# A change to a kernel

A Trainium2 kernel in Tile. Each change is traced through the code before it is run; then its result is given, and at the end why.

## The inputs

From the reference program:

~~~python
D_MODEL = 2048
BATCH = 1
SEQ = 512
DEPTH = 1
MEM_LEN = 256
EPS = 1e-6
NEG = -1e30
BIG = 1e30
NSA_HEADS = 8
NSA_KV_HEADS = 2
NSA_GROUP = NSA_HEADS // NSA_KV_HEADS
NSA_DK = 128
NSA_DV = 128
CMP_LEN = 32
CMP_STRIDE = 16
CMP_HIDDEN = 256
SEL_BLOCK = 64
SEL_TOP = 16
WINDOW = 512
NSA_QBLOCK = 64
GLA_HEADS = 4
GLA_DK = 128
GLA_DV = 256
GLA_GATE_RANK = 16
GLA_GATE_NORM = 16.0
GLA_CHUNK = 64
D_MIX = NSA_HEADS * NSA_DV + GLA_HEADS * GLA_DV
MEM_HEADS = 4
MEM_DH = 128
D_FF = -(-8 * D_MODEL // (3 * 256)) * 256
IN_SIZES = (
    NSA_HEADS * NSA_DK,
    NSA_KV_HEADS * NSA_DK, NSA_KV_HEADS * NSA_DV,
    NSA_KV_HEADS * NSA_DK, NSA_KV_HEADS * NSA_DV,
    NSA_KV_HEADS * NSA_DK, NSA_KV_HEADS * NSA_DV,
    3 * NSA_HEADS,
    GLA_HEADS * GLA_DK, GLA_HEADS * GLA_DK,
    GLA_HEADS * GLA_DV,
    GLA_GATE_RANK,
    GLA_HEADS * GLA_DV,
)
D_IN = sum(IN_SIZES)
kernel_name = 'hymba_nsa_gla_alibi_memory_block'
~~~

The reference program's inputs, by name, type and shape:

~~~text
x: float32 [1, 512, 2048]
mem: float32 [1, 256, 2048]
g_mix: float32 [1, 2048]
w_in: float32 [1, 2048, 5672]
b_nsa_gate: float32 [1, 24]
g_q: float32 [1, 128]
g_kc: float32 [1, 128]
g_ks: float32 [1, 128]
g_kw: float32 [1, 128]
pe_k: float32 [1, 32, 128]
pe_v: float32 [1, 32, 128]
w_ck1: float32 [1, 4096, 256]
w_ck2: float32 [1, 256, 128]
w_cv1: float32 [1, 4096, 256]
w_cv2: float32 [1, 256, 128]
g_nsa_out: float32 [1, 128]
w_gk2: float32 [1, 16, 512]
b_gk: float32 [1, 512]
g_gla_out: float32 [1, 256]
w_out: float32 [1, 2048, 2048]
g_cross: float32 [1, 2048]
g_mem: float32 [1, 2048]
w_cq: float32 [1, 2048, 512]
w_ck: float32 [1, 2048, 512]
w_cv: float32 [1, 2048, 512]
g_cq: float32 [1, 128]
g_ck: float32 [1, 128]
w_co: float32 [1, 512, 2048]
g_ffn: float32 [1, 2048]
w_gu: float32 [1, 2048, 11264]
w_down: float32 [1, 5632, 2048]
~~~

## The kernel

This version passes the check below. Lines that stand in the diff are not repeated here, as marked.

~~~python
import math
from contextlib import ExitStack
import numpy as np
import concourse.bass as bass
import concourse.tile as tile
from concourse import mybir
from concourse._compat import with_exitstack
F32 = mybir.dt.float32
F32R = mybir.dt.float32r
U32 = mybir.dt.uint32
AF = mybir.ActivationFunctionType
OP = mybir.AluOpType
AX = mybir.AxisListType
T = 512
D = 2048
KT = D // 128
MEM = 256
NT = T // 128
D_FF = 5632
NF = D_FF // 128
FCH = 11
FT = NF // FCH
# ... lines 23 to 31 stand in the diff
for _name, _w in (("g_mix", 16), ("g_cross", 16), ("g_mem", 16), ("g_ffn", 16), ("g_q", 1), ("g_kc", 1),
                  ("g_ks", 1), ("g_kw", 1), ("g_nsa", 1), ("g_gla", 2), ("b_gk", 4), ("g_cq", 1), ("g_ck", 1),
                  ("b_gate", 1), ("pe_k", 32), ("pe_v", 32), ("eps", 1), ("one", 1), ("valid", 4)):
    SV[_name] = (_n, _n + _w)
    _n += _w
NSV = _n
@with_exitstack
def hybrid_block(ctx: ExitStack, tc: tile.TileContext, x_t, mem_t, sv, cmat, mreset, umask, w_a, w_gate, w_b,
                 w_gk2, w_c1, w_c2, w_out, w_cq, w_ck, w_cv, w_co, w_gu, w_down, y_t):
# ... lines 41 to 52 stand in the diff
    def split(hi, lo, src, gain=None):
        if gain is None:
            S.copy(hi, src)
            V.tensor_sub(lo, src, hi)
        else:
            S.activation(hi, src, AF.Copy, scale=gain)
            V.scalar_tensor_tensor(lo, src, gain, hi, op0=OP.mult, op1=OP.subtract)
    def split_row(src, gain=None, tag="X"):
        pair = row(tag, F32R), row(tag, F32R)
        split(*pair, src, gain)
# ... lines 63 to 76 stand in the diff
            c = a % 1024
            return hi[:, c:c + n], lo[:, c:c + n]
    def mm3(ps, lhs, rhs, start, stop):
        mm(ps, lhs[0], rhs[0], start=start, stop=False)
        mm(ps, lhs[0], rhs[1], start=False, stop=False)
# ... lines 82 to 148 stand in the diff
    acc = [bank("mm") for _ in range(NT)]
    for kt in range(KT):
        if kt % 4 == 0:
            w = Weights(w_b[0, kt // 4], 2048)
        xr = row("U")
        nc.sync.dma_start(xr, x_t[:, kt, :])
        xt = split_row(xr, vec("g_mix", kt))
        xg.append(xt)
        if kt == 0:
            S.activation(ss, xr, AF.Square)
        else:
            sq = row("sq")
            S.activation(sq, xr, AF.Square)
            V.tensor_add(ss, ss, sq)
        for i in range(NT):
            mm3(acc[i], part(xt, 128 * i, 128), w(512 * (kt % 4), 512), start=kt == 0, stop=kt == KT - 1)
    rs = token_norm(ss, D)
    rc = token_norm_col(ss, D, NT)
# ... lines 167 to 184 stand in the diff
        return project(Weights(w_a[n], 2048), xg)
    ga = row("U")
    gates = pool.tile([128, NT, 24], F32, name="gates")
    ps = project(Weights(w_gate, 56 * KT), xg, m=56)
    V.tensor_mul(ga[:56], ps, rs[:56])
    sg = row("q1")
    V.tensor_scalar(sg[32:56], ga[32:56], vec("b_gate", p=slice(32, 56)), None, op0=OP.add)
    S.activation(sg[32:56], sg[32:56], AF.Exp, scale=-1.0)
    V.tensor_scalar(sg[32:56], sg[32:56], 1.0, None, op0=OP.add)
    V.reciprocal(sg[32:56], sg[32:56])
    pg = bank()
    for i in range(NT):
        PE.transpose(pg[:, 24 * i:24 * i + 24], sg[32:56, 128 * i:128 * i + 128], ident[32:56, 32:56])
    V.tensor_copy(gates, pg[:, :24 * NT].rearrange("p (i h) -> p i h", h=24))
    gcmp = gates.rearrange("p i (h b) -> p i h b", b=3)[:, :, :, 0]
    va = SV["valid"][0]
# ... lines 201 to 207 stand in the diff
        V.tensor_mul(k, ps, rs)
        return q, k
    def gla_head(h, q, k):
        c, u = row("U"), row("U")
        pz = bank()
        mm(pz, gk2[:, 128 * h:128 * h + 128], ga[:16], start=True, stop=True)
        b = vec("b_gk", h)
        t1 = row("sq")
        S.activation(t1, pz, AF.Abs, bias=b)
        S.activation(t1, t1, AF.Exp, scale=-1.0)
        S.activation(t1, t1, AF.Ln, bias=one)
        la = row("q1")
        V.tensor_scalar(la, pz, b, 0.0, op0=OP.add, op1=OP.min)
        V.tensor_sub(la, la, t1)
        V.tensor_tensor_scan(c, reset, la, 0.0, op0=OP.mult, op1=OP.add)
        e64 = sb([128, 8], "e64", 2)
        e128 = sb([128, 4], "e128", 2)
        c8 = c.rearrange("p (n s) -> p n s", s=64)
        V.tensor_copy(e64, c8[:, :, 63])
        V.tensor_sub(u.rearrange("p (n s) -> p n s", s=64), e64[:, :, None].to_broadcast([128, 8, 64]), c8)
        at = sb([128, 1280], "P", 2)
        G.memset(at[:, :512], 0.0)
        diag = at[:, :512].rearrange("p (j i) -> p j i", i=128)
        def place(n, ps):
            m = um[n // 4][:, 128 * (n % 4):128 * (n % 4) + 128][:, None, :].to_broadcast([128, NT, 128])
            V.copy_predicated(diag, m, ps.rearrange("p (j i) -> p j i", i=128))
        ps = bank()
        for j in range(NT):
            b = slice(128 * j, 128 * j + 128)
            mm(ps[:, b], k[:, b], q[:, b], start=True, stop=True)
        place(7, ps)
        def level(s, ex):
            def v(t):
                return t.rearrange("p (n t s) -> p n t s", t=2, s=s)
            V.tensor_mul(v(ex)[:, :, 0], v(k)[:, :, 0], v(ex)[:, :, 0])
            V.tensor_mul(v(ex)[:, :, 1], v(q)[:, :, 1], v(ex)[:, :, 1])
            return ex
        for n, s in enumerate(LEVELS):
            ex = row("e")
            e4 = ex.rearrange("p (n t s) -> p n t s", t=2, s=s)
            if s == 64:
                src = [u.rearrange("p (n t s) -> p n t s", t=2, s=s), c.rearrange("p (n t s) -> p n t s", t=2, s=s)]
                sign = 1.0
            else:
                c3 = c.rearrange("p (n s) -> p n s", s=2 * s)
                V.tensor_sub(ex.rearrange("p (n s) -> p n s", s=2 * s), c3,
                             c3[:, :, s - 1:s].to_broadcast([128, T // (2 * s), 2 * s]))
                src = [e4, e4]
                sign = -1.0
            S.activation(e4[:, :, 0], src[0][:, :, 0], AF.Exp, scale=sign / GATE_NORM)
            S.activation(e4[:, :, 1], src[1][:, :, 1], AF.Exp, scale=1.0 / GATE_NORM)
            qk = level(s, ex)
            ps = bank()
            for j in range(NT):
                b = slice(128 * j, 128 * j + 128)
                mm(ps[:, b], qk[:, b], qk[:, b], start=True, stop=True)
            place(n, ps)
        for s, e in ((128, e64), (256, e128)):
            half = s // 2
            ev = e.rearrange("p (n t) -> p n t", t=2)
            cv_ = c.rearrange("p (n t s) -> p n t s", t=2, s=half)[:, :, 1]
            uv_ = u.rearrange("p (n t s) -> p n t s", t=2, s=half)[:, :, 0]
            shp = [128, T // s, half]
            V.tensor_add(cv_, cv_, ev[:, :, 0:1].to_broadcast(shp))
            V.tensor_add(uv_, uv_, ev[:, :, 1:2].to_broadcast(shp))
            if s == 128:
                V.tensor_add(e128, ev[:, :, 0], ev[:, :, 1])
            ex = row("e")
            e4 = ex.rearrange("p (n t s) -> p n t s", t=2, s=s)
            S.activation(e4[:, :, 0], u.rearrange("p (n t s) -> p n t s", t=2, s=s)[:, :, 0], AF.Exp,
                         scale=1.0 / GATE_NORM)
            S.activation(e4[:, :, 1], c.rearrange("p (n t s) -> p n t s", t=2, s=s)[:, :, 1], AF.Exp,
                         scale=1.0 / GATE_NORM)
            qk = level(s, ex)
            ps = bank()
            if s == 128:
                mm(ps[:, 0:128], qk[:, 0:128], qk[:, 128:256], start=True, stop=True)
                mm(ps[:, 128:256], qk[:, 256:384], qk[:, 384:512], start=True, stop=True)
                V.tensor_copy(at[:, 512:640], ps[:, 0:128])
                V.tensor_copy(at[:, 1152:1280], ps[:, 128:256])
            else:
                mm(ps[:, 0:256], qk[:, 0:128], qk[:, 256:512], start=True, stop=True)
                mm(ps[:, 256:512], qk[:, 128:256], qk[:, 256:512], start=True, stop=True)
                V.tensor_copy(at[:, 640:1152], ps)
        return at
    def gla_out(h, at):
        off = (512, 896, 1152)
# ... lines 295 to 301 stand in the diff
                mm(o[:, 128 * j:128 * j + 128], v, at[:, 128 * j:128 * j + 128], start=j == 0, stop=j in (0, 3))
                if j < 3:
# ... lines 304 to 331 stand in the diff
            p8 = vecs[:, a:a + 8][:, :, None].to_broadcast([128, 8, 31])
            for kv in range(2):
                src = us[kv].rearrange("p (n l) -> p l n", l=16)
# ... lines 335 to 345 stand in the diff
        V.tensor_mul(h1, pre, h1)
        pt = bank()
        for m in range(2):
            PE.transpose(pt[:, 64 * m:64 * m + 64], h1[:, 128 * m:128 * m + 128], ident[:64, :64])
        ht = sb([128, 2, 64], "ht", 1)
        V.tensor_copy(ht, pt[:, :128].rearrange("p (m n) -> p m n", n=64))
        return ht
    def short_rows(n):
        us = []
        for kv in range(2):
            ps = in_tile(n + kv)
            u = row("U")
# ... lines 358 to 395 stand in the diff
        sm = sb([128, 3, NT], "sm", 2)
# ... lines 397 to 404 stand in the diff
        V.tensor_sub(pc, mn[:, 0, :][:, :, None].to_broadcast([128, NT, 32]), pc)
        S.activation(pc, pc, AF.Exp)
        V.reduce_sum(sm[:, 0, :], pc, axis=AX.X)
        ps_ = []
        for b in range(2):
            p = sb([128, 1280], "P", 2)
# ... lines 411 to 417 stand in the diff
                S.activation(pi, pi, AF.Exp, bias=mn[:, 1 + b, i:i + 1], scale=-1.0,
                             accum_out=sm[:, 1 + b, i:i + 1])
            ps_.append(p)
        cf = sb([128, 3, NT], "cf", 2)
        V.reciprocal(cf, sm)
        V.tensor_mul(cf, cf, gates[:, :, 3 * h:3 * h + 3].rearrange("p i b -> p b i"))
        V.tensor_mul(pc, pc, cf[:, 0, :][:, :, None].to_broadcast([128, NT, 32]))
# ... lines 425 to 460 stand in the diff
        nsa_head(h)
    for m in range(8):
        ps = in_tile(24 + m)
        r1, e = row("q1"), row("e")
        V.tensor_mul(r1, ps, rs)
        S.activation(e, r1, AF.Exp, scale=-1.0)
# ... lines 467 to 488 stand in the diff
            S.activation(ss, xr, AF.Square)
        else:
            sq = row("sq")
            S.activation(sq, xr, AF.Square)
            V.tensor_add(ss, ss, sq)
    mixp = [split_row(t) for t in mix]
    xs = []
    for m in range(KT):
# ... lines 497 to 504 stand in the diff
        ps = project(Weights(w_out[m], 2048), mixp)
# ... lines 506 to 527 stand in the diff
        mn = sb([128, 3, NT], "mn", 2)
        halves = []
        for a in range(2):
            s = bank()
            for i in range(2):
                mm(s[:, MEM * i:MEM * i + MEM], cq[h][:, 128 * (2 * a + i):128 * (2 * a + i) + 128], ck[h],
                   start=True, stop=True)
            p = row("e")
            V.tensor_reduce(mn[:, 0, 2 * a:2 * a + 2], s.rearrange("p (i n) -> p i n", i=2), axis=AX.X, op=OP.max,
                            negate=True)
            for i in range(2):
                j = 2 * a + i
                S.activation(p[:, MEM * i:MEM * i + MEM], s[:, MEM * i:MEM * i + MEM], AF.Exp,
                             bias=mn[:, 0, j:j + 1], scale=1.0, accum_out=sm[:, 0, j:j + 1])
            V.reciprocal(mn[:, 1, 2 * a:2 * a + 2], sm[:, 0, 2 * a:2 * a + 2])
            for i in range(2):
                j = 2 * a + i
# ... lines 545 to 551 stand in the diff
                c = MEM * (i % 2) + 128 * b
                PE.transpose(tp[:, 128 * i:128 * i + 128], halves[i // 2][:, c:c + 128], ident)
# ... lines 554 to 560 stand in the diff
        w = Weights(w_co[mq], 2048)
        for mi in range(4):
            m = 4 * mq + mi
            ps = bank("mm")
            for h in range(4):
                mm3(ps, w(512 * h + 128 * mi, 128), oc[h], start=h == 0, stop=h == 3)
            residual(m, ps, xs[m], ss)
            x2g.append(split_row(xs[m], vec("g_ffn", m)))
    rs = token_norm(ss, D)
    def gate_up(f):
        pg = project(Weights(w_gu[2 * f], 2048), x2g)
        pu = project(Weights(w_gu[2 * f + 1], 2048), x2g)
        g1, s1 = row("q1"), row("sq")
        V.tensor_mul(g1, pg, rs)
# ... lines 575 to 581 stand in the diff
            for mi in range(4):
                m = 4 * mq + mi
                ps = bank("mm")
                for f in range(FT):
                    mm3(ps, w(512 * mi + 128 * f, 128), hs[f], start=f == 0, stop=f == FT - 1)
                V.tensor_add(xs[m], ps, xs[m])
                if c == FCH - 1:
                    nc.sync.dma_start(y_t[m], xs[m])
    hs = []
    for f in range(NF):
        hs.append(gate_up(f))
        if f % FT == 0 and f:
            down(f // FT - 1, hs[f - FT:f])
    down(FCH - 1, hs[-FT:])
_OUT = (16, 128, 512)
def _a_tiles(w):
    k, n = w.shape
    return np.ascontiguousarray(w.reshape(k // 128, 128, n // 128, 128).transpose(2, 1, 0, 3)).reshape(
        n // 128, 128, k)
def _b_group(w):
    return np.ascontiguousarray(w.reshape(4, 4, 128, w.shape[1]).transpose(0, 2, 1, 3)).reshape(4, 128, -1)
# ... lines 603 to 619 stand in the diff
        um[:, a] = (j // (2 * s) == i // (2 * s)) & (j % (2 * s) < s) & (i % (2 * s) >= s)
    um[:, 7] = j == i
    return cm, reset, um.reshape(128, 1024)
def _pack(inputs):
    a = {k: np.asarray(v) for k, v in inputs.items()}
    f = np.float32
    w_in = a["w_in"][0]
    cols = {}
    o = 0
    for name, n in (("q", 1024), ("k_c", 256), ("v_c", 256), ("k_s", 256), ("v_s", 256), ("k_w", 256), ("v_w", 256),
                    ("g", 24), ("q_l", 512), ("k_l", 512), ("v_l", 1024), ("a_l", 16), ("r_l", 1024)):
        cols[name] = w_in[:, o:o + n]
        o += n
    tiles = []
    for h in range(GH):
        tiles += [cols["q_l"][:, 128 * h:128 * h + 128], cols["k_l"][:, 128 * h:128 * h + 128]]
    for name in ("k_c", "v_c", "k_s", "k_w", "q", "r_l"):
        tiles.append(cols[name])
    w_a = _a_tiles(np.concatenate(tiles, axis=1))
    wg = np.zeros((D, 56), f)
    wg[:, 0:16] = cols["a_l"]
    wg[:, 32:56] = cols["g"]
    w_gate = np.ascontiguousarray(wg.reshape(KT, 128, 56).transpose(1, 0, 2)).reshape(128, KT * 56)
    w_b = np.stack([_b_group(cols["v_l"][:, :512]), _b_group(cols["v_l"][:, 512:]),
                    _b_group(np.concatenate([cols["v_s"], cols["v_w"]], axis=1))])
    def col(v):
        return v.reshape(-1, 128).T
    sv = np.zeros((128, NSV), f)
    def put(name, v):
        s = SV[name]
        sv[:, s[0]:s[1]] = v
    for name in ("g_mix", "g_cross", "g_mem", "g_ffn", "g_q", "g_kc", "g_ks", "g_kw", "b_gk", "g_cq", "g_ck"):
        put(name, col(a[name][0]))
    put("g_nsa", col(a["g_nsa_out"][0]))
    put("g_gla", col(a["g_gla_out"][0]))
    sv[32:56, SV["b_gate"][0]] = a["b_nsa_gate"][0]
    put("pe_k", a["pe_k"][0].T)
    put("pe_v", a["pe_v"][0].T)
    put("eps", 1e-6)
    put("one", 1.0)
    put("valid", (np.arange(128)[:, None] + 128 * np.arange(4)[None, :] >= 31).astype(f))
    def c1(w):
        return np.ascontiguousarray(w.reshape(4, 8, 128, 256).transpose(0, 2, 1, 3)).reshape(4, 128, 2048)
    def c2(w):
        return w.reshape(2, 128, 128).transpose(1, 0, 2)
    gu = a["w_gu"][0]
    wgu = np.ascontiguousarray(gu.reshape(KT, 128, 2, NF, 128).transpose(3, 2, 1, 0, 4)).reshape(2 * NF, 128, 2048)
    dn = a["w_down"][0]
    wdn = np.ascontiguousarray(dn.reshape(FCH, FT, 128, 4, 4, 128).transpose(0, 3, 2, 4, 1, 5)).reshape(
        FCH, 4, 128, 2048)
    co = np.ascontiguousarray(a["w_co"][0].reshape(4, 128, 4, 512).transpose(2, 1, 0, 3)).reshape(4, 128, 2048)
    cm, reset, um = _constants()
    return {
        "x_t": np.ascontiguousarray(a["x"][0].T.reshape(KT, 128, T).transpose(1, 0, 2)),
        "mem_t": np.ascontiguousarray(a["mem"][0].T.reshape(KT, 128, MEM).transpose(1, 0, 2)).reshape(128, KT * MEM),
        "sv": sv, "cmat": cm, "mreset": reset, "umask": um, "w_a": w_a, "w_gate": w_gate, "w_b": w_b,
        "w_gk2": np.ascontiguousarray(a["w_gk2"][0]),
        "w_c1": np.stack([c1(a["w_ck1"][0]), c1(a["w_cv1"][0])]),
        "w_c2": np.ascontiguousarray(np.stack([c2(a["w_ck2"][0]), c2(a["w_cv2"][0])], axis=1)),
        "w_out": _a_tiles(a["w_out"][0]), "w_cq": _a_tiles(a["w_cq"][0]), "w_ck": _a_tiles(a["w_ck"][0]),
        "w_cv": _b_group(a["w_cv"][0]), "w_co": co, "w_gu": wgu, "w_down": wdn,
    }
def kernel(**inputs):
    import concourse.bacc as bacc
    from concourse.bass_utils import run_bass_kernel_spmd
    arrays = _pack(inputs)
    nc = bacc.Bacc("TRN2", target_bir_lowering=False, num_devices=1)
    args = [nc.dram_tensor(k, v.shape, mybir.dt.from_np(v.dtype), kind="ExternalInput").ap()
            for k, v in arrays.items()]
    args.append(nc.dram_tensor("out_0_dram", _OUT, F32, kind="ExternalOutput").ap())
    with tile.TileContext(nc) as tc:
        hybrid_block(tc, *args)
    r = run_bass_kernel_spmd(nc, [arrays], core_ids=[0])
    y = r.results[0]["out_0_dram"].reshape(D, T)
    return np.ascontiguousarray(y.T).reshape(1, T, D)
~~~

## The check

Each version is built for the chip and then run in the instruction-level simulator with its race detector on. The run must end, and the outputs must be finite and agree with the reference within bounds. A version can fail by a data race, a semaphore race, a deadlock, NaN or inf, wrong values, a read of memory that it has not written, or a refusal by the build. The simulator fills memory that was never written with NaN and refuses most reads of bytes that still belong to an earlier tile. Tile gives a tile its slot at its first write; tiles of one tag take their slots in the order in which the code first writes them, while other ready work may be reordered; a deadlock over slots is found when the kernel is built.

## Change 1, to the kernel above

~~~diff
--- before.py
+++ after.py
@@ -23,9 +23,11 @@
 NH = 8
 GH = 4
 GATE_NORM = 16.0
+EPS = 1e-6
 HEAD_SCALE = 128.0 ** -0.5
 LEVELS = (64, 32, 16, 8, 4, 2, 1)
 POFF = (0, 128, 384, 768)
+PTB = 1
 TOFF = (0, 512, 896, 1152)
 SV = {}
 _n = 0
@@ -41,12 +43,13 @@
     nc = tc.nc
     V, S, G, PE = nc.vector, nc.scalar, nc.gpsimd, nc.tensor
     pool = ctx.enter_context(tc.tile_pool(name="sb", bufs=1))
+    dram = ctx.enter_context(tc.tile_pool(name="dram", bufs=12, space=bass.MemoryType.DRAM))
     psp = ctx.enter_context(tc.tile_pool(name="ps", bufs=1, space=bass.MemoryType.PSUM))
     def sb(shape, tag, bufs, dt=F32):
         return pool.tile(shape, dt, name=tag, tag=tag, bufs=bufs)
     def bank(tag="at"):
-        return psp.tile([128, 512], F32, name=tag, tag=tag, bufs=4)
-    BUFS = {"X": 32, "U": 26, "e": 2, "q1": 2, "sq": 2, "rs": 2, "nb": 1, "ss": 1}
+        return psp.tile([128, 512], F32, name=tag, tag=tag, bufs={"mm": 4, "at": 3, "o": 1}[tag])
+    BUFS = {"X": 32, "U": 21, "Q": 4, "e": 2, "q1": 2, "sq": 3, "sh": 1, "sl": 1, "rs": 2, "nb": 1, "ss": 1}
     def row(tag, dt=F32):
         return sb([128, 512], tag, BUFS[tag], dt)
     mm = PE.matmul
@@ -63,14 +66,14 @@
         return pair
     class Weights:
         def __init__(self, src, cols):
-            raw = sb([128, 2048], "w", 2)
-            nc.sync.dma_start(raw[:, :cols], src)
             self.parts = []
             with tc.high_priority(offset=400):
                 for a in range(0, cols, 1024):
                     b = min(a + 1024, cols)
+                    raw = sb([128, 1024], "w", 3)
+                    nc.sync.dma_start(raw[:, :b - a], src[:, a:b])
                     hi, lo = sb([128, 1024], "wh", 3, F32R), sb([128, 1024], "wl", 3, F32R)
-                    split(hi[:, :b - a], lo[:, :b - a], raw[:, a:b])
+                    split(hi[:, :b - a], lo[:, :b - a], raw[:, :b - a])
                     self.parts.append((hi, lo))
         def __call__(self, a, n):
             hi, lo = self.parts[a // 1024]
@@ -82,67 +85,122 @@
         mm(ps, lhs[1], rhs[0], start=False, stop=stop)
     def part(pair, a, n):
         return pair[0][:, a:a + n], pair[1][:, a:a + n]
-    def weights(src, cols):
-        w = sb([128, 2048], "w", 2)[:, :cols]
-        nc.sync.dma_start(w, src)
-        return w
     vecs = pool.tile([128, NSV], F32, name="vecs")
-    cm = pool.tile([128, 896], F32, name="cm")
+    cm = pool.tile([128, 768], F32, name="cm")
     um = [row("U").bitcast(U32) for _ in range(2)]
     gk2 = row("U")[:16]
     reset = row("U")
-    c2 = pool.tile([128, 2, 2, 128], F32, name="c2")
     S.dma_start(vecs, sv)
     S.dma_start(cm, cmat)
     for i in range(2):
         S.dma_start(um[i], umask[:, 512 * i:512 * i + 512])
     S.dma_start(reset, mreset)
     S.dma_start(gk2, w_gk2)
-    S.dma_start(c2, w_c2)
     S.preload_act_table_set("natural_log_exp_and_others")
-    ident, ones = cm[:, 0:128], cm[:, 128:256]
-    dist, cdist = cm[:, 256:768], cm[:, 768:896]
+    ident = cm[:, 0:128]
+    ones_r = pool.tile([128, 128], F32R, name="ones_r")
+    dist, cdist = cm[:, 128:640], cm[:, 640:768]
     def vec(name, i=0, p=slice(0, 128)):
         a = SV[name][0] + i
         return vecs[p, a:a + 1]
     eps, one = vec("eps"), vec("one")
+    S.activation(ones_r, ident, AF.Copy, bias=1.0, scale=0.0)
     gains = pool.tile([128, 2], F32, name="gains")
     V.tensor_scalar(gains[:, 0:1], vec("g_q"), -HEAD_SCALE, None, op0=OP.mult)
     V.tensor_scalar(gains[:, 1:2], vec("g_cq"), HEAD_SCALE, None, op0=OP.mult)
     g_q, g_cq = gains[:, 0:1], gains[:, 1:2]
-    def inv_rms(dst, src, n, p=slice(0, 128)):
-        S.activation(dst, src, AF.Ln, bias=eps[p], scale=1.0 / n)
+    def inv_rms(dst, src, n, tmp):
+        S.activation(dst, src, AF.Ln, bias=eps, scale=1.0 / n)
         S.activation(dst, dst, AF.Exp, scale=-0.5)
+        S.activation(tmp, dst, AF.Square)
+        V.scalar_tensor_tensor(tmp, src, n * EPS, tmp, op0=OP.add, op1=OP.mult)
+        V.tensor_scalar(tmp, tmp, -0.5 / n, 1.5, op0=OP.mult, op1=OP.add)
+        V.tensor_mul(dst, dst, tmp)
+    def column_sums(sq, cols=T):
+        hi, lo = row("sh", F32R)[:, :cols], row("sl", F32R)[:, :cols]
+        split(hi, lo, sq)
+        ps = bank()[:, :cols]
+        mm(ps, ones_r, hi, start=True, stop=False)
+        mm(ps, ones_r, lo, start=False, stop=True)
+        return ps
     def token_norm(ss, n, cols=T):
-        ps = bank()
-        mm(ps[:, :cols], ones, ss, start=True, stop=True)
         rs = row("rs")[:, :cols]
-        inv_rms(rs, ps[:, :cols], n)
+        inv_rms(rs, column_sums(ss, cols), n, row("sq")[:, :cols])
         return rs
     def token_norm_col(ss, n, tiles):
         ps = bank()
         for i in range(tiles):
-            mm(ps[:, i:i + 1], ss[:, 128 * i:128 * i + 128], ones[:, 0:1], start=True, stop=True)
+            mm(ps[:, i:i + 1], ss[:, 128 * i:128 * i + 128], one, start=True, stop=True)
         rc = sb([128, 4], "rc", 2)[:, :tiles]
-        inv_rms(rc, ps[:, :tiles], n)
+        inv_rms(rc, ps[:, :tiles], n, sb([128, 4], "rt", 1)[:, :tiles])
         return rc
     def head_norm(ps, rs, gain, dst, cols=T):
         q1 = row("q1")[:, :cols]
         V.tensor_mul(q1, ps, rs)
         sq = row("sq")[:, :cols]
         S.activation(sq, q1, AF.Square)
-        pn = bank()[:, :cols]
-        mm(pn, ones, sq, start=True, stop=True)
-        r = row("sq")[:, :cols]
-        inv_rms(r, pn, 128)
-        V.scalar_tensor_tensor(dst, q1, gain, r, op0=OP.mult, op1=OP.mult)
+        pn = column_sums(sq, cols)
+        r, t = row("sq")[:, :cols], row("sq")[:, :cols]
+        inv_rms(r, pn, 128, t)
+        if isinstance(dst, tuple):
+            V.scalar_tensor_tensor(t, q1, gain, r, op0=OP.mult, op1=OP.mult)
+            split(*dst, t)
+        else:
+            V.scalar_tensor_tensor(dst, q1, gain, r, op0=OP.mult, op1=OP.mult)
     def project(w, src, cols=T, m=128):
         ps = bank("mm")
         for kt in range(len(src)):
-            f = mm3 if isinstance(w, Weights) else mm
-            lhs = w(m * kt, m) if isinstance(w, Weights) else w[:, m * kt:m * kt + m]
-            f(ps[:m, :cols], lhs, src[kt], start=kt == 0, stop=kt == len(src) - 1)
+            mm3(ps[:m, :cols], w(m * kt, m), src[kt], start=kt == 0, stop=kt == len(src) - 1)
         return ps[:m, :cols]
+    def natural(src, lhs, cols, dsts, scale):
+        acc = [bank("mm") for _ in dsts]
+        for kq in range(4):
+            w = Weights(src[kq], 4 * cols)
+            for k in range(4):
+                kt = 4 * kq + k
+                for i in range(len(dsts)):
+                    mm3(acc[i][:, :cols], lhs(kt, i), w(cols * k, cols), start=kt == 0, stop=kt == KT - 1)
+        for i, d in enumerate(dsts):
+            r = scale() if i == 0 else r
+            if isinstance(d, tuple):
+                split(*d, acc[i][:, :cols], r[:, i:i + 1])
+            else:
+                S.activation(d, acc[i][:, :cols], AF.Copy, scale=r[:, i:i + 1])
+    mg = []
+    ssm = row("ss")
+    for kq in range(4):
+        t = sb([128, 1024], "w", 3)
+        nc.sync.dma_start(t, mem_t[:, 1024 * kq:1024 * kq + 1024])
+        for k2 in range(2):
+            pair = row("X", F32R), row("X", F32R)
+            for k in range(2):
+                kt = 4 * kq + 2 * k2 + k
+                p = part(pair, MEM * k, MEM)
+                split(*p, t[:, MEM * (2 * k2 + k):MEM * (2 * k2 + k) + MEM], vec("g_mem", kt))
+                mg.append(p)
+            a = t[:, 512 * k2:512 * k2 + 512]
+            if kq + k2 == 0:
+                S.activation(ssm, a, AF.Square)
+            else:
+                sq = row("sq")
+                S.activation(sq, a, AF.Square)
+                V.tensor_add(ssm, ssm, sq)
+    sm_ = ssm[:, :MEM]
+    def mem_scale():
+        V.tensor_add(sm_, sm_, ssm[:, MEM:])
+        return token_norm_col(sm_, D, 2)
+    cv = [row("U") for _ in range(2)]
+    natural(w_cv, lambda kt, i: part(mg[kt], 128 * i, 128), 512, cv, mem_scale)
+    rsm = token_norm(sm_, D, MEM)
+    ck = [row("U") for _ in range(2)]
+    for h in range(4):
+        ps = project(Weights(w_ck[h], 2048), mg, MEM)
+        head_norm(ps, rsm, vec("g_ck"), ck[h // 2][:, MEM * (h % 2):MEM * (h % 2) + MEM], MEM)
+    memkv = []
+    for t in ck + cv:
+        d = dram.tile([128, 512], F32, name="memkv")
+        nc.sync.dma_start(d, t)
+        memkv.append(d)
     xg = []
     ss = row("ss")
     vl = []
@@ -167,18 +225,6 @@
     vl.append([row("U") for _ in range(NT)])
     for i in range(NT):
         V.tensor_scalar(vl[0][i], acc[i], rc[:, i:i + 1], None, op0=OP.mult)
-    def natural(src, lhs, cols, dsts, scale, load=Weights):
-        acc = [bank("mm") for _ in dsts]
-        for kq in range(4):
-            w = load(src[kq], 4 * cols)
-            for k in range(4):
-                kt = 4 * kq + k
-                for i in range(len(dsts)):
-                    f = mm3 if load is Weights else mm
-                    rhs = w(cols * k, cols) if load is Weights else w[:, cols * k:cols * k + cols]
-                    f(acc[i][:, :cols], lhs(kt, i), rhs, start=kt == 0, stop=kt == KT - 1)
-        for i, d in enumerate(dsts):
-            S.activation(d, acc[i][:, :cols], AF.Copy, scale=scale[:, i:i + 1])
     def x_lhs(kt, i):
         return part(xg[kt], 128 * i, 128)
     def in_tile(n):
@@ -201,7 +247,7 @@
     V.tensor_mul(gcmp, gcmp, vecs[:, va:va + NT][:, :, None].to_broadcast([128, NT, NH]))
     mix = [None] * KT
     def gla_prepare(h):
-        q, k = row("U"), row("U")
+        q, k = row("Q"), row("Q")
         ps = in_tile(2 * h)
         V.scalar_tensor_tensor(q, ps, HEAD_SCALE, rs, op0=OP.mult, op1=OP.mult)
         ps = in_tile(2 * h + 1)
@@ -295,7 +341,7 @@
         os = []
         pn = None
         for m in range(2):
-            o = bank()
+            o = bank("at" if m else "o")
             col = 256 * (h % 2) + 128 * m
             for j in range(NT):
                 v = vl[h // 2][j][:, col:col + 128]
@@ -304,28 +350,30 @@
                     n = 128 * (3 - j)
                     mm(o[:, 128 * j + 128:512], v, at[:, off[j]:off[j] + n], start=j == 0, stop=False)
             os.append(o)
-        pn = bank()
-        for m in range(2):
-            sq = row("sq")
-            S.activation(sq, os[m], AF.Square)
-            mm(pn, ones, sq, start=m == 0, stop=m == 1)
+        sq, s1 = row("sq"), row("sq")
+        S.activation(sq, os[0], AF.Square)
+        S.activation(s1, os[1], AF.Square)
+        V.tensor_add(sq, sq, s1)
+        pn = column_sums(sq)
         r = row("sq")
-        inv_rms(r, pn, 256)
+        inv_rms(r, pn, 256, row("sq"))
         for m in range(2):
             t = row("U")
             V.scalar_tensor_tensor(t, os[m], vec("g_gla", m), r, op0=OP.mult, op1=OP.mult)
-            mix[8 + 2 * h + m] = t
+            d = dram.tile([128, 512], F32, name="gla")
+            nc.sync.dma_start(d, t)
+            mix[8 + 2 * h + m] = d
     for h in range(GH):
         q, k = gla_prepare(h)
-        if h == 1:
+        if h == 2:
             vl.append([row("U") for _ in range(NT)])
-            natural(w_b[1], x_lhs, 512, vl[1], rc)
+            natural(w_b[1], x_lhs, 512, vl[1], lambda: rc)
         at = gla_head(h, q, k)
         gla_out(h, at)
     def compress(which, us, pe):
         acc = bank()
         for lu in range(4):
-            w = weights(w_c1[which, lu], 2048)
+            w = Weights(w_c1[which, lu], 2048)
             blk = row("U").rearrange("p (l n) -> p l n", n=64)
             G.memset(blk, 0.0)
             a = SV[pe][0] + 8 * lu
@@ -335,11 +383,12 @@
                 l0 = 8 * (lu % 2)
                 n0 = lu // 2
                 V.tensor_add(blk[:, :, 32 * kv:32 * kv + 31], src[:, l0:l0 + 8, n0:n0 + 31], p8)
+            pair = split_row(blk.rearrange("p l n -> p (l n)"), tag="U")
             for l in range(8):
-                mm(acc[:64, :256], blk[:, l, :], w[:, 256 * l:256 * l + 256],
-                   start=lu == 0 and l == 0, stop=lu == 3 and l == 7)
+                mm3(acc[:64, :256], part(pair, 64 * l, 64), w(256 * l, 256),
+                    start=lu == 0 and l == 0, stop=lu == 3 and l == 7)
         pre = acc[:64, :256]
-        h1 = sb([64, 256], "h1", 1)
+        h1 = row("nb")[:64, :256]
         S.activation(h1, pre, AF.Exp, scale=-1.0)
         V.tensor_scalar(h1, h1, 1.0, None, op0=OP.add)
         V.reciprocal(h1, h1)
@@ -358,38 +407,40 @@
             V.tensor_mul(u, ps, rs)
             us.append(u)
         return us
-    kc = pool.tile([128, 64], F32, name="kc")
+    c2 = row("U").rearrange("p (a m d) -> p a m d", a=2, m=2)
+    nc.sync.dma_start(c2, w_c2)
+    kc = pool.tile([128, 64], F32R, name="kch"), pool.tile([128, 64], F32R, name="kcl")
     ht = compress(0, short_rows(8), "pe_k")
     pk = bank()
     for m in range(2):
         mm(pk[:, :64], c2[:, 0, m, :], ht[:, m, :], start=m == 0, stop=m == 1)
     sk = sb([128, 64], "sk", 1)
     S.activation(sk, pk[:, :64], AF.Square)
-    pn = bank()
-    mm(pn[:, :64], ones, sk, start=True, stop=True)
+    pn = column_sums(sk, 64)
     rk = sb([128, 64], "rk", 1)
-    inv_rms(rk, pn[:, :64], 128)
-    V.scalar_tensor_tensor(kc, pk[:, :64], vec("g_kc"), rk, op0=OP.mult, op1=OP.mult)
-    vc = pool.tile([32, 2, 128], F32, name="vc")
+    inv_rms(rk, pn[:, :64], 128, sk)
+    V.scalar_tensor_tensor(sk, pk[:, :64], vec("g_kc"), rk, op0=OP.mult, op1=OP.mult)
+    split(*kc, sk)
+    vc = pool.tile([32, 256], F32R, name="vch"), pool.tile([32, 256], F32R, name="vcl")
     ht = compress(1, short_rows(10), "pe_v")
     pv = bank()
     for kv in range(2):
         for m in range(2):
             mm(pv[:32, 128 * kv:128 * kv + 128], ht[:, m, 32 * kv:32 * kv + 32], c2[:, 1, m, :],
                start=m == 0, stop=m == 1)
-    V.tensor_copy(vc, pv[:32, :256].rearrange("p (a b) -> p a b", b=128))
+    split(*vc, pv[:32, :256])
     keys = [[None, None], [None, None]]
     for b in range(2):
         for kv in range(2):
             ps = in_tile(12 + 2 * b + kv)
-            keys[b][kv] = row("U")
+            keys[b][kv] = row("U", F32R), row("U", F32R)
             head_norm(ps, rs, vec(("g_ks", "g_kw")[b]), keys[b][kv])
-    vsw = [row("U") for _ in range(NT)]
-    natural(w_b[2], x_lhs, 512, vsw, rc)
+    vsw = [(row("U", F32R), row("U", F32R)) for _ in range(NT)]
+    natural(w_b[2], x_lhs, 512, vsw, lambda: rc)
     def nsa_head(h):
         kv = h // 4
         slope = 2.0 ** -(h + 1)
-        qn = row("U")
+        qn = row("Q", F32R), row("Q", F32R)
         head_norm(in_tile(16 + h), rs, g_q, qn)
         nb = row("nb")
         V.tensor_scalar(nb, dist, slope, None, op0=OP.mult)
@@ -397,8 +448,7 @@
         mn = sb([128, 3, NT], "mn", 2)
         psc = bank()
         for i in range(NT):
-            mm(psc[:, 32 * i:32 * i + 32], qn[:, 128 * i:128 * i + 128], kc[:, 32 * kv:32 * kv + 32],
-               start=True, stop=True)
+            mm3(psc[:, 32 * i:32 * i + 32], part(qn, 128 * i, 128), part(kc, 32 * kv, 32), start=True, stop=True)
         pc = sb([128, NT, 32], "pc", 2)
         V.scalar_tensor_tensor(pc.rearrange("p i n -> p (i n)"), cdist, slope, psc[:, :128], op0=OP.mult, op1=OP.add)
         V.tensor_reduce(mn[:, 0, :], pc, axis=AX.X, op=OP.min)
@@ -411,7 +461,7 @@
             for i in range(NT):
                 n = 128 * (i + 1)
                 s = bank()
-                mm(s[:, :n], qn[:, 128 * i:128 * i + 128], keys[b][kv][:, :n], start=True, stop=True)
+                mm3(s[:, :n], part(qn, 128 * i, 128), part(keys[b][kv], 0, n), start=True, stop=True)
                 pi = p[:, POFF[i]:POFF[i] + n]
                 V.tensor_tensor_reduce(pi, s[:, :n], nb[:, 512 - n:], scale=1.0, scalar=3e38, op0=OP.add,
                                        op1=OP.min, accum_out=mn[:, 1 + b, i:i + 1])
@@ -425,36 +475,30 @@
         pct = bank()
         for i in range(NT):
             PE.transpose(pct[:32, 128 * i:128 * i + 128], pc[:, i, :], ident)
-        pcs = row("U")[:32]
-        S.copy(pcs, pct[:32])
-        pts = []
+        pcs = row("e", F32R)[:32], row("e", F32R)[:32]
+        split(*pcs, pct[:32])
+        o = bank("o")
+        mm3(o, part(vc, 128 * kv, 128), pcs, start=True, stop=False)
         for b in range(2):
             for i in range(NT):
                 n = 128 * (i + 1)
                 pi = ps_[b][:, POFF[i]:POFF[i] + n]
                 V.tensor_scalar(pi, pi, cf[:, 1 + b, i:i + 1], None, op0=OP.mult)
-            pt = sb([128, 1280], "PT", 2)
+            pt = sb([128, 1280], "PH", PTB, F32R), sb([128, 1280], "PL", PTB, F32R)
             for j in range(NT):
                 n = 128 * (NT - j)
                 tp = bank()
                 for i in range(j, NT):
                     PE.transpose(tp[:, 128 * (i - j):128 * (i - j) + 128],
                                  ps_[b][:, POFF[i] + 128 * j:POFF[i] + 128 * j + 128], ident)
-                (S.copy if j % 2 else V.tensor_copy)(pt[:, TOFF[j]:TOFF[j] + n], tp[:, :n])
-            pts.append(pt)
-        o = bank()
-        mm(o, vc[:, kv, :], pcs, start=True, stop=False)
-        for b in range(2):
-            for j in range(NT):
-                col = 256 * b + 128 * kv
-                mm(o[:, 128 * j:], vsw[j][:, col:col + 128], pts[b][:, TOFF[j]:TOFF[j] + 128 * (NT - j)],
-                   start=False, stop=b == 1 and j == NT - 1)
+                split(*part(pt, TOFF[j], n), tp[:, :n])
+                mm3(o[:, 128 * j:], part(vsw[j], 256 * b + 128 * kv, 128), part(pt, TOFF[j], n),
+                    start=False, stop=b == 1 and j == NT - 1)
         sq = row("sq")
         S.activation(sq, o, AF.Square)
-        pn = bank()
-        mm(pn, ones, sq, start=True, stop=True)
+        pn = column_sums(sq)
         r = row("sq")
-        inv_rms(r, pn, 128)
+        inv_rms(r, pn, 128, row("sq"))
         mix[h] = row("U")
         V.scalar_tensor_tensor(mix[h], o, vec("g_nsa"), r, op0=OP.mult, op1=OP.mult)
     for h in range(NH):
@@ -467,22 +511,10 @@
         V.tensor_scalar(e, e, 1.0, None, op0=OP.add)
         V.reciprocal(e, e)
         V.tensor_mul(r1, r1, e)
-        V.tensor_mul(mix[8 + m], mix[8 + m], r1)
-    mg = []
-    ssm = row("ss")[:, :MEM]
-    for kq in range(4):
-        t = sb([128, 1280], ("P", "PT")[kq % 2], 2)[:, :1024]
-        nc.sync.dma_start(t, mem_t[:, 1024 * kq:1024 * kq + 1024])
-        for k in range(4):
-            mt = t[:, 256 * k:256 * k + 256]
-            if kq + k == 0:
-                S.activation(ssm, mt, AF.Square)
-            else:
-                sq = row("sq")[:, :MEM]
-                S.activation(sq, mt, AF.Square)
-                V.tensor_add(ssm, ssm, sq)
-            V.tensor_scalar(mt, mt, vec("g_mem", 4 * kq + k), None, op0=OP.mult)
-            mg.append(mt)
+        t = row("U")
+        nc.sync.dma_start(t, mix[8 + m])
+        V.tensor_mul(t, t, r1)
+        mix[8 + m] = t
     def residual(m, ps, xr, ss):
         V.tensor_add(xr, ps, xr)
         if m == 0:
@@ -497,8 +529,6 @@
         t = row("U")
         nc.sync.dma_start(t, x_t[:, m, :])
         xs.append(t)
-    rsm = token_norm(ssm, D, MEM)
-    rcm = token_norm_col(ssm, D, 2)
     ss = row("ss")
     x1g = []
     for m in range(KT):
@@ -506,22 +536,16 @@
         residual(m, ps, xs[m], ss)
         x1g.append(split_row(xs[m], vec("g_cross", m)))
     rs = token_norm(ss, D)
+    ckt, cv = [row("U") for _ in range(2)], [row("U") for _ in range(2)]
+    for t, d in zip(ckt + cv, memkv):
+        nc.sync.dma_start(t, d)
+    ck = [ckt[h // 2][:, MEM * (h % 2):MEM * (h % 2) + MEM] for h in range(4)]
     cq = []
     for h in range(4):
         ps = project(Weights(w_cq[h], 2048), x1g)
-        t = row("U")
+        t = row("Q")
         head_norm(ps, rs, g_cq, t)
         cq.append(t)
-    ck = []
-    for h in range(4):
-        if h % 2 == 0:
-            t2 = row("U")
-        ps = project(weights(w_ck[h], 2048), mg, MEM)
-        t = t2[:, MEM * (h % 2):MEM * (h % 2) + MEM]
-        head_norm(ps, rsm, vec("g_ck"), t, MEM)
-        ck.append(t)
-    cv = [row("U") for _ in range(2)]
-    natural(w_cv, lambda kt, i: mg[kt][:, 128 * i:128 * i + 128], 512, cv, rcm, weights)
     oc = []
     for h in range(4):
         sm = sb([128, 3, NT], "sm", 2)
@@ -545,7 +569,7 @@
                 pi = p[:, MEM * i:MEM * i + MEM]
                 V.tensor_scalar(pi, pi, mn[:, 1, j:j + 1], None, op0=OP.mult)
             halves.append(p)
-        o = bank()
+        o = bank("o")
         for b in range(2):
             tp = bank()
             for i in range(NT):
@@ -554,7 +578,7 @@
             pt = row("U")
             (S.copy if b else V.tensor_copy)(pt, tp)
             mm(o, cv[b][:, 128 * h:128 * h + 128], pt, start=b == 0, stop=b == 1)
-        oc.append(split_row(o, tag="U"))
+        oc.append(split_row(o))
     ss = row("ss")
     x2g = []
     for mq in range(4):
@@ -575,7 +599,13 @@
         S.activation(s1, g1, AF.Silu)
         V.tensor_mul(s1, s1, rs)
         V.tensor_mul(g1, pu, s1)
-        return split_row(g1, tag="U")
+        c, i = divmod(f, FT)
+        if i == 0 and c % 2 == 0:
+            return split_row(g1, tag="U")
+        t = sb([128, 1280], ("P", "P", "PH", "PL")[i], 2 if i < 2 else PTB, F32R)
+        pair = t[:, :512], t[:, 512:1024]
+        split(*pair, g1)
+        return pair
     def down(c, hs):
         for mq in range(4):
             w = Weights(w_down[c, mq], 2048)
@@ -603,17 +633,16 @@
 def _constants():
     f = np.float32
     p = np.arange(128)
-    cm = np.zeros((128, 896), f)
+    cm = np.zeros((128, 768), f)
     cm[:, 0:128] = np.eye(128, dtype=f)
-    cm[:, 128:256] = 1.0
     d = p[:, None] + 384 - np.arange(512)[None, :]
-    cm[:, 256:768] = np.where(d >= 0, d, 1e33)
+    cm[:, 128:640] = np.where(d >= 0, d, 1e33)
     reset = np.zeros((128, 512), f)
     reset[:] = np.arange(512) % 64 != 0
     t = p[:, None, None] + 128 * np.arange(4)[None, :, None]
     n = np.arange(32)[None, None, :]
     cd = np.where((t >= 16 * n + 31) & (n < 31), t - (16 * n + 15.5), 1e33)
-    cm[:, 768:896] = cd.reshape(128, 128)
+    cm[:, 640:768] = cd.reshape(128, 128)
     j, i = p[:, None], p[None, :]
     um = np.zeros((128, 8, 128), np.uint32)
     for a, s in enumerate(LEVELS):
~~~

### Trace

1. Hunks in order.
- Constants: `EPS`, `PTB = 1`.
- Pools: a DRAM pool of 12 bufs; PSUM tags mm 4, at 3, o 1; U 26→21, Q 4, sq 3, sh/sl 1.
- `Weights`: raw tiles of 1024 columns, tag w with 3 bufs, DMA inside the priority block.
- `weights` removed; `cm` 896→768; `ones_r`; Newton step in `inv_rms`; `column_sums`; pair output in `head_norm`; `natural` moved up.
- Memory keys and values computed first and kept in DRAM as `memkv`.
- GLA: q and k in Q, outputs to DRAM, second `vl` at h == 2.
- `compress` by `mm3`; c2 in U; h1 in nb; kc, vc, keys, vsw and qn become hi/lo pairs; PT becomes PH/PL; pcs in e.
- Gate loop and cross part read back from DRAM; cq in Q, oc in X; `hs` spread over U, P, PH, PL; `_constants` follows `cm`.

2. SBUF space, in bytes per partition.
- X 65536 + U 43008 + Q 8192 + e 4096 + q1 4096 + sq 6144 + sh/sl 4096 + rs 4096 + nb 2048 + ss 2048 = 143360.
- w, wh, wl at 12288 each bring 180224. `cm` 3072 gives 183296.
- P 10240 and PH/PL 10240 give 203776.
- vecs (148 words, 608 padded), ones_r 512, gains 32, kc 512, vc 2048, gates 384, e64/e128 128, ht 512, sk/rk 512, rc/rt 96, mn/sm/cf 384, pc 1024 add 6752.
- Total 210528, against about 208 KiB. It fits by about 2,300. PSUM is 4 + 3 + 1 = 8 banks.

3. Tag U, 21 slots: can the NSA phase run out?
- GLA holds um 2, gk2, reset, ga, two `vl` groups of 4, c, u, and output tiles that leave once copied to DRAM. That is below 21.
- The compression phase adds c2, two us, blk and a pair at a time; the GLA holders end first.
- keys take 4 pairs = 8 and vsw 4 pairs = 8, so 16. Each head adds `mix[h] = row("U")`. After head 3 the count is 20.
- Eight heads would give 24, but `keys[b][kv]` with `kv = h // 4` has its last reader for kv = 0 in head 3, which frees 4. Heads 4 to 7 go from 16 to 20 again. pcs has moved to e and qn to Q, so nothing else takes U there.
- The gate loop's 8 tiles follow the release of keys and vsw. xs (16) replaces mix as `mixp` is split. Cross: xs 16 + ckt 2 + cv 2 + pt 1 = 21, exactly enough; pt rotates through the one slot. No cycle in this tag.

4. Tag X, 32 slots.
- mg holds 8 pairs = 16 tiles; xg wants 32. mg's last readers are the `w_ck` projections, earlier in the code, so xg continues after them.
- Cross: oc takes 8 after x1g's last reader (w_cq). x2g wants 32, so pair 13 waits for oc, whose last reader is the projection for m = 15.
- Does that projection need the waiting split? `mm3(ps, w(...), oc[h]...)` reads weights and oc; `residual` releases ps without touching x2g. So the projections can run ahead and oc is freed. x1g behind mixp has the same independence: w_out projections read only weights and mixp.

5. Small tags.
- sq with 3 slots: `gla_out` uses sq, s1, r, tmp; sq ends at the split in `column_sums`, before tmp is written. `head_norm` uses sq, r, t in that first-write order.
- sh and sl are freed by the two matmuls. ss with 1 slot: `ssm` ends with `token_norm(sm_, D, MEM)`, before the x loop writes ss.
- e with 2: pcs takes both, freed by `mm3(o, part(vc, ...), pcs, ...)`.
- w: four memory tiles precede all weights in the code and are freed by their splits and squares.
- Bank at, 3: `gla_out` holds os[1] plus pn; pk plus pn is two; compress holds acc for long but projections use mm. Bank o, 1: head h+1 waits for head h's final product, which needs only a pn earlier in tag order.
- PH/PL with one slot: b = 1 waits for b = 0's `mm3(o...)`, already in code before it.

6. `hs`, by trips.
- f = 0: U pair. f = 1: P. f = 2: PH. f = 3: PL. f = 4 (c = 1, i = 0): P, the second slot; then `down(0)` frees U, P, PH, PL.
- f = 5: P freed by down(0); 6, 7: PH, PL. f = 8 (c = 2): U pair; then `down(1)` frees both P.
- Last group c = 10 is even: f = 40 U, then `down(9)`, f = 41 to 43, `down(10)`. No group's first tile needs what only the following `down` frees.

7. Values.
- `inv_rms`: tmp = y²; (src + n·EPS)·y²·(−0.5/n) + 1.5; dst·tmp. This is one Newton step for (src/n + eps)^(−1/2). One PSUM input per VectorE instruction, as the Trainium skill's PSUM page demands.
- In the rk call tmp is `sk`, whose split reads came earlier; it is then rewritten by the scaled product and split into kc.
- `ones_r` is 0·ident + 1 = 1 on every partition; ident is finite and loaded.
- ssm columns 0–255 hold even kt and 256–511 odd kt; `V.tensor_add(sm_, sm_, ssm[:, MEM:])` joins them before both norms, since `scale()` runs inside `natural` before `rsm`.
- `cm` offsets 128:640 and 640:768 agree between kernel and `_constants`. c2's view (a m d) with 2·2·128 matches the packed `w_c2`.
- h == 2 fills `vl[1]` before `vl[h // 2]` reads it.

8. o accumulation. The first `mm3` writes all 512 columns with start, so the bits are set; later ones add to `o[:, 128 * j:]`. The stop mark falls on b = 1, j = 3. Transposes between them go to at banks, so no other `first_mm` clears this bank.

9. DRAM copies. `memkv` holds ck0, ck1, cv0, cv1 and is read back in the same order by `zip(ckt + cv, memkv)`. The gla tiles are 8, indexed 8 + 2h + m, read as 8 + m. Together 12 tiles. The DMA page says a dependent DMA must wait on the first one's completion; these are pool tiles, so Tile adds that wait.

10. Operand legality. All F32R operands come from F32R-typed writes: `split`, or the activation for `ones_r`. Both sides of each `mm3` are F32R; pv, pk and the cross matmuls are F32 on both sides. vc and pcs both start at partition 0 with K = 32. The Trainium skill does not name a rule against float32r with K = 32 or 32 moving columns. Remaining uses of `ones`, `weights`, `rcm` and the old `kc` form: none in the printed lines.

11. Weighing. Space, slots, banks and values all close. The tightest access is U in cross attention at 21 of 21, closed by cq in Q and `oc.append(split_row(o))` in X; next is `mix[h]` at 20 of 21, closed by `kv = h // 4`. The residual risk is a builder rule on the new float32r shapes or a slot order at X. The forecast is a pass.

Verdict before the run: it passes the check (chance of passing: 82 in 100).

### Result

The version passed the check.

## Why change 1 passed

A near version deadlocked:

~~~text
DeadlockException: Deadlock detected!
Tile nb_4514 (needed by I-4515, InstTensorScalarPtr from kernel.py::446) is waiting for a slot of tag 'nb' (without tag= or offset=, a tile's tag is its name) of pool 'sb' (bufs=1); all of that tag's slots are held by nb_4240.
Tile PH_4084 (needed by I-4091, InstTensorCopy from kernel.py::58) is waiting for a slot of tag 'PH' (without tag= or offset=, a tile's tag is its name) of pool 'sb' (bufs=1); all of that tag's slots are held by PH_4056.
[cut]
~~~

From that version to this one:

~~~diff
--- before.py
+++ after.py
@@ -49,5 +49,5 @@
         return pool.tile(shape, dt, name=tag, tag=tag, bufs=bufs)
     def bank(tag="at"):
-        return psp.tile([128, 512], F32, name=tag, tag=tag, bufs=4)
+        return psp.tile([128, 512], F32, name=tag, tag=tag, bufs={"mm": 4, "at": 3, "o": 1}[tag])
     BUFS = {"X": 32, "U": 21, "Q": 4, "e": 2, "q1": 2, "sq": 3, "sh": 1, "sl": 1, "rs": 2, "nb": 1, "ss": 1}
     def row(tag, dt=F32):
@@ -342,5 +342,5 @@
         pn = None
         for m in range(2):
-            o = bank()
+            o = bank("at" if m else "o")
             col = 256 * (h % 2) + 128 * m
             for j in range(NT):
@@ -478,5 +478,6 @@
         pcs = row("e", F32R)[:32], row("e", F32R)[:32]
         split(*pcs, pct[:32])
-        pts = []
+        o = bank("o")
+        mm3(o, part(vc, 128 * kv, 128), pcs, start=True, stop=False)
         for b in range(2):
             for i in range(NT):
@@ -492,11 +493,5 @@
                                  ps_[b][:, POFF[i] + 128 * j:POFF[i] + 128 * j + 128], ident)
                 split(*part(pt, TOFF[j], n), tp[:, :n])
-            pts.append(pt)
-        o = bank()
-        mm3(o, part(vc, 128 * kv, 128), pcs, start=True, stop=False)
-        for b in range(2):
-            for j in range(NT):
-                col = 256 * b + 128 * kv
-                mm3(o[:, 128 * j:], part(vsw[j], col, 128), part(pts[b], TOFF[j], 128 * (NT - j)),
+                mm3(o[:, 128 * j:], part(vsw[j], 256 * b + 128 * kv, 128), part(pt, TOFF[j], n),
                     start=False, stop=b == 1 and j == NT - 1)
         sq = row("sq")
@@ -575,5 +570,5 @@
                 V.tensor_scalar(pi, pi, mn[:, 1, j:j + 1], None, op0=OP.mult)
             halves.append(p)
-        o = bank()
+        o = bank("o")
         for b in range(2):
             tp = bank()
~~~

The weak point is `PTB = 1`: PH and PL have one slot each, and every head writes a `pt` pair for b = 0 and again for b = 1. The second pair gets its slots only after the last reader of the first.

In this version that reader, `mm3(o[:, 128 * j:], part(vsw[j], ...), part(pt, TOFF[j], n), ...)`, stands inside the same j loop. `o` is first written before that loop and has its own bank tag. So b = 0's products need nothing from b = 1.

The near version kept both pairs in `pts` and ran every product afterwards, into an `o` of tag at. Tiles of a tag are first written in code order, so `o` follows b = 1's `tp` banks. Those are emptied by splits into the second `pt`, which waits for PH's slot; the slot is freed only by products that need `o`. The printed part of the message shows the PH wait: PH_4084, needed by an InstTensorCopy, waits while PH_4056 holds the only slot; the wait of `o` for an at bank is read from the code. The nb wait (nb_4240) is likely the next head stalled behind this.

The rule is Tile's, from the check's slot order and the message. Interleaving alone, or the o tag alone, is not run.

The trace in hindsight. The forecast was right. Step 5 decided it: "b = 1 waits for b = 0's `mm3(o...)`, already in code before it", with bank o accounted for beside it. The recount gives the same 210528 bytes, about 2,300 spare, 21 U tiles in cross attention and 12 DRAM tiles. Step 11 called U the tightest and left PH out, though PH is where the near version broke. The build's acceptance settles step 10's doubt about float32r with K = 32 and step 11's doubt about slot order at X, for build and simulator only; the chip is not run.

To carry over. When a tag is cut to one slot, check that the last reader of each tile stands in the code before the next tile's first write, and that the reader's own output tile does not queue in a tag behind tiles that wait for that slot.
